# A change to a kernel

A Trainium2 kernel in raw Bass. Each change is traced through the code before it is run; then its result is given, and at the end why.

## The inputs

From the reference program:

~~~python
D_MODEL = 1024
BATCH = 1
SEQ = 256
DEPTH = 2
N_MIXERS = 4
NORM_EPS = 1e-6
Q_BLOCK = 128
ROPE_THETA = 10000.0
FFN_HIDDEN = -(-(8 * D_MODEL // 3) // 256) * 256
HEAD_DIM = 64
NSA_HEADS = D_MODEL // HEAD_DIM
NSA_GROUPS = 4
NSA_CMP_STRIDE = 16
NSA_CMP_LEN = 2 * NSA_CMP_STRIDE
NSA_CMP_HIDDEN = 4 * HEAD_DIM
NSA_SEL_LEN = 64
NSA_N_SEL = 16
NSA_N_LOCAL = 2
NSA_WINDOW = 512
NSA_IN = NSA_HEADS * HEAD_DIM + 6 * NSA_GROUPS * HEAD_DIM + 3 * NSA_HEADS
MLA_HEADS = D_MODEL // 64
MLA_Q_LORA = 3 * D_MODEL // 8
MLA_KV_LORA = D_MODEL // 4
MLA_NOPE = 64
MLA_ROPE = 32
MLA_V = 64
MLA_IN = MLA_Q_LORA + MLA_KV_LORA + MLA_ROPE
RET_HEADS = D_MODEL // 256
RET_QK = 256
RET_V = 2 * RET_QK
RET_CHUNK = 128
RET_IN = 2 * RET_HEADS * RET_QK + 2 * RET_HEADS * RET_V
SSD_INNER = 2 * D_MODEL
SSD_HEADDIM = 64
SSD_HEADS = SSD_INNER // SSD_HEADDIM
SSD_GROUPS = 4
SSD_STATE = 128
SSD_CONV = 4
SSD_CHUNK = 128
SSD_CONV_CH = SSD_INNER + 2 * SSD_GROUPS * SSD_STATE
~~~

The reference program's inputs, by name, type and shape:

~~~text
x: float32 [1, 256, 1024]
c: float32 [1, 1024]
positions: int32 [1, 256]
ada_w: float32 [2, 1024, 6144]
ada_b: float32 [2, 6144]
norm_mix: float32 [2, 1024]
norm_ffn: float32 [2, 1024]
ffn_w_in: float32 [2, 1024, 5632]
ffn_w_out: float32 [2, 2816, 1024]
nsa_w_in: float32 [1, 1024, 2608]
nsa_q_norm: float32 [1, 64]
nsa_k_norm: float32 [1, 3, 64]
nsa_cmp_pe: float32 [1, 2, 32, 64]
nsa_cmp_w1: float32 [1, 2, 2048, 256]
nsa_cmp_w2: float32 [1, 2, 256, 64]
nsa_w_out: float32 [1, 1024, 1024]
mla_w_in: float32 [1, 1024, 672]
mla_q_a_norm: float32 [1, 384]
mla_kv_a_norm: float32 [1, 256]
mla_w_q_b: float32 [1, 384, 1536]
mla_w_kv_b: float32 [1, 256, 2048]
mla_q_norm: float32 [1, 96]
mla_k_norm: float32 [1, 96]
mla_w_out: float32 [1, 1024, 1024]
ret_w_in: float32 [0, 1024, 6144]
ret_gn_w: float32 [0, 2048]
ret_w_out: float32 [0, 2048, 1024]
ssd_w_in: float32 [0, 1024, 5152]
ssd_conv_w: float32 [0, 4, 3072]
ssd_conv_b: float32 [0, 3072]
ssd_dt_bias: float32 [0, 32]
ssd_a_log: float32 [0, 32]
ssd_d: float32 [0, 32]
ssd_norm: float32 [0, 2048]
ssd_w_out: float32 [0, 2048, 1024]
~~~

## The kernel

This version passes the check below. Parts that the changes do not touch are left out, as marked.

~~~python
from contextlib import ExitStack
import numpy as np
import concourse.bass as bass
from concourse import mybir
F32 = mybir.dt.float32
F32R = mybir.dt.float32r
BF16 = mybir.dt.bfloat16
I32 = mybir.dt.int32
ACT = mybir.ActivationFunctionType
ALU = mybir.AluOpType
X = mybir.AxisListType.X
P = 128
S = 256
T = S // P
D = 1024
KD = D // P
EPS = 1e-6
MASKED = -1e30
FLOOR = -1e29
TINY = 1e-30
H = 16
DH = 64
G = 4
R = H // G
STRIDE = 16
CLEN = 32
NCMP = S // STRIDE - 1
CP = 32
CM = CLEN * DH // P
CH = 256
NSA_IN = H * DH + 6 * G * DH + 3 * H
QL, KVL, ROT, NOPE = 384, 256, 32, 64
DQ = NOPE + ROT
MLA_IN = QL + KVL + ROT
FH = 2816
HU = 256
FU = FH // HU
FK = FH // P
# ... lines 39 to 54 left out
IN1 = DOWN0 + FK
# ... lines 56 to 74 left out
def _batches(n, *who):
    TP_EMPTIED.extend(who[i % len(who)] for i in range(n))
    return len(TP_EMPTIED) - n
# ... lines 78 to 88 stand in the diff
T_H1 = _batches(4, "st")
T_CQ = _batches(3, "st")
T_Q1 = _batches(8, "act")
T_K1 = _batches(8, "dve")
# ... lines 93 to 100 left out
def trunk(nc, x_in, c_in, positions, ada_w, ada_b, norm_mix, norm_ffn, ffn_w_in, ffn_w_out,
# ... lines 102 to 105 left out
    with ctx:
        def sb(name, shape, dt, stack=ctx):
            return stack.enter_context(nc.sbuf_tensor(name, shape, dt))
# ... lines 109 to 117 left out
        st_lo = sb("st_lo", [P, KD, S], F32R)
        gate_rows = sb("gate_rows", [P, 2, D], F32)
        scratch = sb("scratch", [P, 2 * D], F32)
        tfull = sb("tfull", [P, 2, 512], F32)
# ... lines 122 to 128 stand in the diff
        ada_cols = sb("ada_cols", [P, NSEG, KD], F32)
        scale_cols = sb("scale_cols", [P, 4, KD], F32)
        nsa_gains = sb("nsa_gains", [P, 4], F32)
        pe_cols = sb("pe_cols", [P, 2, CM], F32)
# ... lines 133 to 135 left out
        k_gain_row = sb("k_gain_row", [P, DQ], F32)
        pos_i = sb("pos_i", [P, T], I32)
        inv = sb("inv", [P, ROT // 2], F32)
        cs = sb("cs", [P, 2, T, ROT // 2], F32)
# ... lines 140 to 170 stand in the diff
            hid_lo = sb("hid_lo", [P, FK * S], F32R, ffn)
            silu_a = sb("silu_a", [P, 2, T, HU], F32, ffn)
            hid = sb("hid", [P, 2, T, HU], F32, ffn)
        mla = ExitStack()
        with mla:
            proj1 = sb("proj1", [P, T, MLA_IN], F32, mla)
# ... lines 177 to 185 stand in the diff
        o1 = q_tok_flat[:, 0:T * D].rearrange("p (t n) -> p t n", t=T)
        prob1 = k_tok_flat[:, 0:9 * P].rearrange("p (b n) -> p b n", b=3)
        prob1_t = k_tok_flat[:, 9 * P:15 * P].rearrange("p (b n) -> p b n", b=2)
# ... lines 189 to 197 left out
        tp_filled = sem("tp_filled")
        tp_empty_act = sem("tp_empty_act")
        tp_empty_dve = sem("tp_empty_dve")
# ... lines 201 to 212 left out
        consts = sem("consts")
# ... lines 214 to 228 left out
        scored = sem("scored")
        maxed = sem("maxed")
        cmp_scored = sem("cmp_scored")
        cmp_maxed = sem("cmp_maxed")
        cmp_exped = sem("cmp_exped")
        cmp_pv = sem("cmp_pv")
        cmp_added = sem("cmp_added")
# ... lines 236 to 238 left out
        pv_empty = sem("pv_empty")
        o_steps = sem("o_steps")
# ... lines 241 to 326 left out
        def _(sp):
# ... lines 328 to 351 left out
            while b < END // 2:
# ... lines 353 to 362 left out
                src, dst = weight_slot(b)
                load(b)
                sp.dma_start(dst, src).then_inc(landed[b % RING], 16)
# ... lines 366 to 376 left out
        def _(pool):
            steps = [0]
            def link(ins):
                steps[0] += 1
                ins.then_inc(pool_step, 1)
                pool.wait_ge(pool_step, steps[0])
# ... lines 383 to 398 left out
            nc.gpsimd.memset(ident_b[:], 0.0)
            nc.gpsimd.memset(tri[:], 0.0)
            nc.gpsimd.memset(v_cmp[:], 0.0)
            link(nc.gpsimd.memset(cmp_mask[:], 0.0))
# ... lines 403 to 411 stand in the diff
                    base=t * P - CLEN + 1, pattern=[[0, H // 2], [-STRIDE, CP]], channel_multiplier=1)
            last.then_inc(consts, 1)
            pool.wait_ge(ada_used, 2 * KD - 4)
            for a in range(2 * KD, 2 * KD + ARING):
                issue(a)
            for seg in range(2, NSEG):
                acc = ada_acc[:, seg % 2, :]
# ... lines 419 to 422 left out
                for kt in range(KD):
# ... lines 424 to 428 left out
                    add = nc.gpsimd.tensor_tensor(acc, acc, chunk, ALU.add)
# ... lines 430 to 434 left out
        def _(act):
            steps = [0]
            made = [0]
            def link(ins):
                steps[0] += 1
                ins.then_inc(act_step, 1)
                act.wait_ge(act_step, steps[0])
            def high(s, i=None, landed_at=None):
# ... lines 443 to 447 left out
                nc.scalar.activation(part_of(w_hi, s), raw_part(s), ACT.Copy).then_inc(hi_ready, 1)
# ... lines 449 to 454 left out
            def squares_of_x(update):
                for t in range(T):
# ... lines 457 to 460 left out
                    nc.scalar.activation(scratch[:, t * D:(t + 1) * D], x[:, t, :], ACT.Square,
                                         accum_out=stat[:, 0, t:t + 1]).then_inc(squares, 1)
            def high_from_tfull(k0, nk, n_scaled):
                act.wait_ge(t_scaled, n_scaled + 1)
                nc.scalar.activation(st_hi[:, k0:k0 + nk, :], tfull[:, n_scaled % 2, 0:nk * S].rearrange(
                    "p (k s) -> p k s", k=nk), ACT.Copy).then_inc(st_high, 1)
            def high_from_tp(batch, dst):
                act.wait_ge(tp_filled, batch + 1)
                nc.scalar.activation(dst, tp[batch % 2][:], ACT.Copy).then_inc(st_high, 1)
            def attention(n_items, item0, tp0, prob_b, prob_tb):
                for n in range(n_items + 2):
                    if n < n_items:
                        m = item0 + n
                        step, r = divmod(n, R)
                        act.wait_ge(maxed, m + 1)
                        if n >= 3:
                            act.wait_ge(tp_filled, tp0 + n - 2)
                        for t in range(T):
                            w = (t + 1) * P
                            c0 = t * P
# ... lines 481 to 487 stand in the diff
                        act.wait_ge(tp_filled, b + 1)
                        nc.scalar.activation(prob_tb[:, (n - 2) % 2, 0:3 * P], tp[b % 2][:, 0:3 * P],
                                             ACT.Copy).then_inc(tp_empty_act, 1)
            def feed_forward(up, down, unit0, tp0):
                def unit(u, i=None):
                    for q in range(4):
                        s = up + 4 * u + 4 + q
                        b = s // 2
                        if q == 2 and (u > 0 or i is not None):
                            batch = tp0 + u - 1
                            act.wait_ge(tp_filled, at(i, batch + 1, 2))
                            nc.scalar.activation(hid_hi[:, bass.ds(at(i, (u - 1) * 512, 1024), 512)],
                                                 tp[batch % 2][:], ACT.Copy).then_inc(st_high, 1)
# ... lines 501 to 525 left out
            with nc.allow_non_contiguous_dma(reason="vectors laid out over partitions"):
                for dst, src in smalls:
                    act.dma_start(dst, src).then_inc(small_in, 16)
# ... lines 529 to 534 left out
            def empty_unit(unit, s_end, dst, c0, n):
                high_to(s_end + 4)
                unit_done(s_end)
                for t in range(T):
                    ev = nc.scalar.activation(dst[:, t, c0:c0 + n], lin[2 * (unit % 2) + t][:, 0:n], ACT.Copy)
                ev.then_inc(unit_empty_act, 1)
            def blocks_high(b):
                act.wait_ge(a_full, b + 1)
                nc.scalar.activation(a_hi[:].rearrange("p m c -> p (m c)"), scratch[:], ACT.Copy).then_inc(a_high, 1)
# ... lines 544 to 551 left out
            for b in range(2):
                act.wait_ge(tp_filled, T_KVC + b + 1)
                nc.scalar.activation(kv_t[:, b, :], tp[(T_KVC + b) % 2][:], ACT.Copy).then_inc(tp_empty_act, 1)
                act.wait_ge(tp_empty_act, b + 1)
                for odd in range(2):
                    src = kv_t[64 * odd:64 * odd + 64, b, :].rearrange("p (j s) -> p j s", j=2)
                    act.dma_start(z[0:64, b, odd::2, :], src).then_inc(z_done, 16)
                    act.dma_start(z[64:128, b, odd::2, 0:S - 1], src[:, :, 1:S]).then_inc(z_done, 16)
# ... lines 560 to 567 left out
            act.wait_ge(tp_filled, T_SC + 1)
            nc.scalar.activation(sc_t, tp[T_SC % 2][:], ACT.Copy).then_inc(tp_empty_act, 1)
# ... lines 570 to 582 stand in the diff
            squares_of_x(4)
            for m in range(4):
# ... lines 585 to 589 left out
            for u in range(2):
# ... lines 591 to 594 left out
                for t in range(T):
                    ev = nc.scalar.activation(proj1[:, t, 512 * u:512 * u + n],
                                              lin[2 * ((U_IN1 + u) % 2) + t][:, 0:n], ACT.Copy)
                ev.then_inc(unit_empty_act, 1)
            act.wait_ge(unit_empty_act, count_before(UNIT_EMPTIED, U_IN1 + 2, "act"))
            for n, (c0, w) in enumerate(((0, QL), (QL, KVL), (QL + KVL, ROT))):
                for t in range(T):
                    at0 = (2 * n + t) * QL if n < 2 else 4 * QL + t * ROT
                    nc.scalar.activation(scratch[:, at0:at0 + w],
                                         proj1[:, t, c0:c0 + w], ACT.Square,
                                         accum_out=stat[:, 0, 2 * n + t:2 * n + t + 1]).then_inc(squares, 1)
            for m, (k0, nk) in enumerate(((0, 2), (2, 1), (3, 2))):
                high_from_tfull(k0, nk, 12 + m)
            for u in range(3):
                high_to(QB1 + 2 * u + 2 + 4)
                unit_done(QB1 + 2 * u + 2)
                for t in range(T):
                    ev = nc.scalar.activation(q_tok[:, t, 512 * u:512 * u + 512],
                                              lin[2 * ((U_QB1 + u) % 2) + t][:], ACT.Copy)
                ev.then_inc(unit_empty_act, 1)
            for u in range(4):
                high_to(KVB1 + u + 1 + 4)
                unit_done(KVB1 + u + 1)
                for t in range(T):
                    kv = lin[2 * ((U_KVB1 + u) % 2) + t][:].rearrange("p (h d) -> p h d", d=2 * DH)
                    nc.scalar.activation(k_tok[:, t, 4 * u:4 * u + 4, 0:NOPE], kv[:, :, 0:NOPE], ACT.Copy)
                    ev = nc.scalar.activation(v_tok[:, t, 4 * u:4 * u + 4, :], kv[:, :, NOPE:], ACT.Copy)
# ... lines 622 to 628 stand in the diff
            attention(H, 2 * H, T_P1, prob1, prob1_t)
            for m in range(4):
# ... lines 631 to 637 left out
        def _(dve):
# ... lines 639 to 642 left out
            def link(ins):
                steps[0] += 1
                ins.then_inc(dve_step, 1)
                dve.wait_ge(dve_step, steps[0])
            def low(s, i=None):
                dve.wait_ge(hi_ready, at(i, s + 1, 8))
                nc.vector.tensor_tensor(part_of(w_lo, s), raw_part(s), part_of(w_hi, s).bitcast(F32),
                                        ALU.subtract).then_inc(lo_ready, 1)
            def low_to(n):
                while made[0] < n:
                    low(made[0])
                    made[0] += 1
            def reciprocal_roots(n, widths):
                c0 = 0
# ... lines 657 to 677 left out
            def scale_and_split(batch, k0, nk, scale, shift):
# ... lines 679 to 681 left out
                for k in range(nk):
                    src = tp[batch % 2][:, k * S:(k + 1) * S]
                    dst = tfull[:, m % 2, k * S:(k + 1) * S]
# ... lines 685 to 692 left out
                nc.vector.tensor_tensor(
                    st_lo[:, k0:k0 + nk, :], tfull[:, m % 2, 0:nk * S].rearrange("p (k s) -> p k s", k=nk),
                    st_hi[:, k0:k0 + nk, :].bitcast(F32), ALU.subtract).then_inc(st_ready, 1)
# ... lines 696 to 699 left out
            def low_from_tp(batch, hi, lo, i=None):
                counts["st"] += 1
                dve.wait_ge(st_high, at(i, counts["st"], 2))
                nc.vector.tensor_tensor(lo, tp[batch % 2][:], hi.bitcast(F32), ALU.subtract).then_inc(st_ready, 1)
# ... lines 704 to 717 left out
            def update_x(unit, s_end, row, n):
                dve.wait_ge(slot_used, s_end)
                for t in range(T):
                    bank = lin[2 * (unit % 2) + t]
                    tmp = scratch[:, (2 * n + t) * 512:(2 * n + t + 1) * 512]
# ... lines 723 to 730 left out
                for t in range(T):
                    tmp = scratch[:, (2 * n + t) * 512:(2 * n + t + 1) * 512]
                    xs = x[:, t, 512 * n:512 * n + 512]
                    nc.vector.tensor_tensor(xs, xs, tmp, ALU.add).then_inc(resid, 1)
# ... lines 735 to 742 stand in the diff
                        dve.wait_ge(scored, m + 1)
                        bank = score[n % 4]
                        nc.vector.tensor_reduce(nmax[:, n % 4, 0:1], bank[:, 0:P], X, ALU.max, negate=True)
                        nc.vector.tensor_reduce(nmax[:, n % 4, 1:2], bank[:, P:3 * P], X, ALU.max,
                                                negate=True).then_inc(maxed, 1)
                    if 2 <= n < n_items + 2 and TP_EMPTIED[tp0 + n - 2] == "dve":
                        b = tp0 + n - 2
# ... lines 750 to 757 stand in the diff
                    for q in range(4):
                        s = up + 4 * u + 4 + q
                        if q == 2 and (u > 0 or i is not None):
                            batch = tp0 + u - 1
                            dve.wait_ge(st_high, at(i, st0 + u, 2))
                            cols = bass.ds(at(i, (u - 1) * 512, 1024), 512)
                            nc.vector.tensor_tensor(hid_lo[:, cols], tp[batch % 2][:],
                                                    hid_hi[:, cols].bitcast(F32),
                                                    ALU.subtract).then_inc(st_ready, 1)
# ... lines 767 to 781 left out
                counts["silu"] = silu0 + T * FU
                made[0] = down + 4
# ... lines 784 to 789 stand in the diff
            pieces, left = [], two_pi
            for bits in (7, 8, 8):
                scale = 2.0 ** (bits - 1 - np.floor(np.log2(left)))
# ... lines 793 to 818 left out
            for a in range(2 * KD):
# ... lines 820 to 826 left out
                nc.vector.scalar_tensor_tensor(ada_acc[:, seg, :], raw_half(a), cond[:, kt:kt + 1],
                                               ada_acc[:, seg, :], ALU.mult, ALU.add).then_inc(ada_used, 1)
# ... lines 829 to 862 left out
            def blocks_low():
# ... lines 864 to 866 left out
                nc.vector.tensor_tensor(a_lo[:].rearrange("p m c -> p (m c)"), scratch[:],
                                        a_hi[:].rearrange("p m c -> p (m c)").bitcast(F32),
                                        ALU.subtract).then_inc(a_ready, 1)
            def scaled_copy(batch, dst, gain):
                dve.wait_ge(tp_filled, batch + 1)
                nc.vector.tensor_scalar(dst, tp[batch % 2][:], gain, None, ALU.mult).then_inc(tp_empty_dve, 1)
            def normed_queries(half_of):
                c0 = half_of * D // 2
# ... lines 875 to 900 left out
            normed_queries(0)
            low_to(28)
# ... lines 903 to 912 stand in the diff
            link(group_norm(kc.unsqueeze(1), 0, 1, DH, scratch[:, DH:2 * DH].unsqueeze(1)))
            reciprocal_roots(1, [(1, DH)])
# ... lines 915 to 917 left out
            for g in range(G):
                ins = nc.vector.tensor_copy(v_cmp[CP * g:CP * g + CP, g, :],
                                            sc[0][CP * g:CP * g + CP, DH:2 * DH])
            ins.then_inc(xn_ready, 1)
            for u in range(4):
# ... lines 923 to 999 stand in the diff
                                st_lo[:, 2 * m:2 * m + 2, :].rearrange("p k s -> p (k s)"))
            output_low(T_O0)
            low_to(OUT0 + 8)
# ... lines 1003 to 1014 left out
            low_to(DOWN0 + FK + 4)
            for n in range(2):
# ... lines 1017 to 1023 stand in the diff
            dve.wait_ge(squares, counts["squares"])
            reciprocal_roots(6, [(2, QL), (2, KVL), (2, ROT)])
            for n, (c0, w) in enumerate(((0, QL), (QL, KVL), (QL + KVL, ROT))):
# ... lines 1027 to 1076 left out
            for t in range(T):
                src = k_tok[:, t, :, 0:NOPE]
                link(nc.vector.tensor_tensor(
                    src, src, stat[:, 3, t * H:(t + 1) * H].unsqueeze(2).broadcast_to([P, H, NOPE]), ALU.mult))
                ins = nc.vector.tensor_tensor(
                    src, src, k_gain_row[:, 0:NOPE].unsqueeze(1).broadcast_to([P, H, NOPE]), ALU.mult)
# ... lines 1083 to 1094 stand in the diff
                for t in range(T):
                    ins = nc.vector.tensor_tensor(og[:, t], ps[:, t], cf[:, t * R:(t + 1) * R].unsqueeze(
                        2).broadcast_to([P, R, DH]), ALU.mult)
                ins.then_inc(pv_empty, 1)
# ... lines 1099 to 1113 left out
        def _(pe):
# ... lines 1115 to 1124 left out
            def emptied(batch):
                who = TP_EMPTIED[batch]
                empty = {"act": tp_empty_act, "dve": tp_empty_dve, "st": st_ready}[who]
                return empty, count_before(TP_EMPTIED, batch + 1, who)
            def wait_tp(batch):
                if batch >= 2:
                    pe.wait_ge(*emptied(batch - 2))
            def transposes(batch, pieces, rows=P):
                wait_tp(batch)
                for n, src in enumerate(pieces):
                    ins = nc.tensor.transpose(tp[batch % 2][0:rows, n * P:(n + 1) * P], src, ident[:])
                ins.then_inc(tp_filled, 1)
# ... lines 1137 to 1184 left out
            def reduce_row(seg):
                wait_acc(seg)
                for n in range(2):
# ... lines 1188 to 1204 stand in the diff
                        transposes(tp0 + i, [prob_b[:, i % 3, j * P:(j + 1) * P] for j in range(3)])
                    if n >= 3:
                        i = n - 3
                        step, r = divmod(i, R)
                        pe.wait_ge(*emptied(tp0 + i))
                        if r == 0 and step >= 2:
                            pe.wait_ge(pv_empty, step0 + step - 1)
                        bank = lin[step % 2]
                        pt = prob_tb[:, i % 2, :]
                        nc.tensor.matmul(bank[:, r * DH:(r + 1) * DH], pt[:, 0:P], v_of(i, 0),
                                         start=True, stop=True)
                        lo = (R + r) * DH
                        nc.tensor.matmul(bank[:, lo:lo + DH], pt[:, P:2 * P], v_of(i, 0), start=True, stop=False)
                        ins = nc.tensor.matmul(bank[:, lo:lo + DH], pt[:, 2 * P:3 * P], v_of(i, 1),
                                               start=False, stop=True)
                        if r == R - 1:
                            ins.then_inc(pv_done, 1)
            def feed_forward(up, down, unit0, tp0, tp_h, up_reduce=(), down_reduce=lambda: None):
# ... lines 1223 to 1239 left out
                def hidden(u, i=None):
                    batch = tp0 + u
# ... lines 1242 to 1259 left out
                for k in range(FK):
# ... lines 1261 to 1263 left out
                    for t in range(T):
                        c0 = k * S + t * P
# ... lines 1266 to 1288 left out
            for b in range(2):
                c0 = 1024 + 256 * b
# ... lines 1291 to 1299 left out
            pe.wait_ge(*emptied(T_SC))
# ... lines 1301 to 1316 left out
            next_tokens()
            transposes(T_KC, [scratch[:, 2 * DH:4 * DH]])
# ... lines 1319 to 1368 stand in the diff
            reduce_columns(4)
            reduce_row(5)
# ... lines 1371 to 1376 left out
            unit(U_IN1, IN1, FOUR, 512, stationary, st_wait(stationary_number(T_H1)))
# ... lines 1378 to 1384 left out
            pe.wait_ge(*emptied(T_CQ + 1))
            for u in range(3):
                unit(U_QB1 + u, QB1 + 2 * u, [[0, 1], [2]], 512, stationary)
            pe.wait_ge(*emptied(T_CQ + 2))
# ... lines 1389 to 1399 left out
            pe.wait_ge(*emptied(T_K1 - 1))
            pe.wait_ge(*emptied(T_P1 - 1))
# ... lines 1402 to 1406 left out
            pe.wait_ge(pv_empty, 8 + 4)
# ... lines 1408 to 1431 left out
~~~

## The check

Each version is built for the chip and then run in the instruction-level simulator with its race detector on. The run must end, and the outputs must be finite and agree with the reference within bounds. A version can fail by a data race, a semaphore race, a deadlock, NaN or inf, wrong values, a read of memory that it has not written, or a refusal by the build. The simulator fills memory that was never written with NaN and refuses most reads of bytes that still belong to an earlier tile.

## Change 1, to the kernel above

~~~diff
--- before.py
+++ after.py
@@ -78,11 +78,11 @@
 T_H0 = _batches(4, "st")
 T_KVC = _batches(2, "act")
 T_SC = _batches(1, "act")
-T_K = _batches(4, "dve")
+T_K = _batches(4, "act")
 T_Q = _batches(4, "dve")
 T_KC = _batches(1, "dve")
+T_PC = _batches(2, "act")
 T_P0 = _batches(2 * H, "act", "dve")
-T_PC = _batches(2, "act")
 T_O0 = _batches(4, "st")
 T_HF0 = _batches(4, "st")
 T_HID0 = _batches(FU, "st")
@@ -122,7 +122,7 @@
         ident = sb("ident", [P, P], F32)
         ident_b = sb("ident_b", [P, P], BF16)
         ones = sb("ones", [P, P], F32)
-        tri = sb("tri", [P, 3, P], BF16)
+        tri = sb("tri", [P, P], BF16)
         cmp_mask = sb("cmp_mask", [P, T, H // 2 * CP], BF16)
         cond = sb("cond", [P, KD], F32)
         gain_cols = sb("gain_cols", [P, 4, KD], F32)
@@ -140,31 +140,35 @@
         trig = sb("trig", [P, 3, T * ROT // 2], F32)
         stat = sb("stat", [P, 8, 32], F32)
         nmax = sb("nmax", [P, 4, 2], F32)
-        sums = sb("sums", [P, 2, T * R], F32)
+        sums = sb("sums", [P, 4, T * R], F32)
         coef = sb("coef", [P, 3, T * R], F32)
         lin = [ctx.enter_context(nc.psum_tensor(f"lin{n}", [P, 512], F32)) for n in range(4)]
         tp = [ctx.enter_context(nc.psum_tensor(f"tp{n}", [P, 512], F32)) for n in range(2)]
         sc = [ctx.enter_context(nc.psum_tensor(f"sc{n}", [P, 512], F32)) for n in range(2)]
         score = [sc[0], sc[1], lin[2], lin[3]]
+        CMP_BANKS = [lin[2], lin[3], lin[0], lin[1]]
         nsa = ExitStack()
         with nsa:
             proj = sb("proj", [P, T, NSA_IN], F32, nsa)
             kdup_o = sb("kdup_o", [P, 2, T * G * 2 * DH], F32, nsa)
             q_t = sb("q_t", [P, H // 2, S], F32, nsa)
-            k_t = sb("k_t", [P, 2, G, S], F32, nsa)
+            k_even = sb("k_even", [P, 2, G, S], F32, nsa)
             z = sb("z", [P, 2, G, S], F32, nsa)
-            a_hi = sb("a_hi", [P, CM, G * CP], F32R, nsa)
             a_lo = sb("a_lo", [P, CM, G * CP], F32R, nsa)
-            kc_t = sb("kc_t", [P, P], F32, nsa)
+            kc_t = sb("kc_t", [P, 2, G, CP], F32, nsa)
             gates = sb("gates", [P, T, 3 * H], F32, nsa)
             v_cmp = sb("v_cmp", [P, G, DH], F32, nsa)
             cstat = sb("cstat", [P, 3, H], F32, nsa)
+            compression = ExitStack()
+            with compression:
+                a_hi = sb("a_hi", [P, CM, G * CP], F32R, compression)
+            k_odd = sb("k_odd", [P, 2, G, S], F32, nsa)
+            k_t = [k_even, k_odd]
         z_flat = z[:].rearrange("p b g s -> p (b g s)")
         prob = z_flat[:, 0:9 * P].rearrange("p (b n) -> p b n", b=3)
         prob_t = z_flat[:, 9 * P:15 * P].rearrange("p (b n) -> p b n", b=2)
-        probc_t = z_flat[:, 0:2 * 512].rearrange("p (b n) -> p b n", b=2)
+        probc_t = scratch[:, 0:2 * 512].rearrange("p (b n) -> p b n", b=2)
         sc_t = z_flat[:, 3 * 512:4 * 512]
-        kv_t = k_t[:, :, 0:2, :].rearrange("p b g s -> p b (g s)")
         ffn = ExitStack()
         with ffn:
             hid_hi = sb("hid_hi", [P, FK * S], F32R, ffn)
@@ -177,9 +181,11 @@
             q_tok = sb("q_tok", [P, T, H * DQ], F32, mla)
             k_tok = sb("k_tok", [P, T, H, DQ], F32, mla)
             v_tok = sb("v_tok", [P, T, H, DH], F32, mla)
-            q1_t = sb("q1_t", [DQ, H, S], F32, mla)
-            k1_t = sb("k1_t", [DQ, H, S], F32, mla)
-        qsq = q_t[:].rearrange("p k s -> p (k s)")
+            q1_t = sb("q1_t", [P, H, S], F32, mla)
+            k1_t = sb("k1_t", [P, H, S], F32, mla)
+        q_flat = q_t[:].rearrange("p k s -> p (k s)")
+        qsq = q_flat[:, 0:1024]
+        kv_t = q_flat[:, 1024:2048].rearrange("p (b n) -> p b n", b=2)
         o0 = kdup_o[:, :, :].rearrange("p t n -> p (t n)").rearrange("p (t n) -> p t n", t=T)
         q_tok_flat = q_tok[:, :, :].rearrange("p t n -> p (t n)")
         k_tok_flat = k_tok[:, :, :, :].rearrange("p t h d -> p (t h d)")
@@ -403,9 +409,8 @@
             for t in (ident, ident_b):
                 nc.gpsimd.affine_select(out=t[:], in_=t[:], compare_op=ALU.not_equal, fill=1.0, base=0,
                                         pattern=[[-1, P]], channel_multiplier=1)
-            for n in (0, 2):
-                nc.gpsimd.affine_select(out=tri[:, n, :], in_=tri[:, n, :], compare_op=ALU.is_ge, fill=MASKED,
-                                        base=0, pattern=[[-1, P]], channel_multiplier=1)
+            nc.gpsimd.affine_select(out=tri[:], in_=tri[:], compare_op=ALU.is_ge, fill=MASKED,
+                                    base=0, pattern=[[-1, P]], channel_multiplier=1)
             for t in range(T):
                 last = nc.gpsimd.affine_select(
                     out=cmp_mask[:, t, :], in_=cmp_mask[:, t, :], compare_op=ALU.is_ge, fill=MASKED,
@@ -481,7 +486,7 @@
                             e = nc.scalar.activation(
                                 prob_b[:, n % 3, c0:c0 + w], score[n % 4][:, c0:c0 + w], ACT.Exp,
                                 bias=nmax[:, n % 4, t:t + 1],
-                                accum_out=sums[:, step % 2, t * R + r:t * R + r + 1])
+                                accum_out=sums[:, step % 4, t * R + r:t * R + r + 1])
                         e.then_inc(exped, 1)
                     if n >= 2 and TP_EMPTIED[tp0 + n - 2] == "act":
                         b = tp0 + n - 2
@@ -570,13 +575,23 @@
             empty_unit(U_GATE, GATE0 + 2, proj, 2560, 48)
             act.wait_ge(unit_empty_act, 8)
             nc.scalar.activation(gates[:], proj[:, :, 2560:2608], ACT.Exp, scale=-1.0).then_inc(gate_exp, 1)
-            for odd in range(2):
-                act.wait_ge(cmp_maxed, odd + 1)
-                nc.scalar.activation(tfull[:, odd, :], tfull[:, odd, :], ACT.Exp).then_inc(cmp_exped, 1)
+            for b in range(2):
+                for m in range(2):
+                    batch = T_K + 2 * b + m
+                    act.wait_ge(tp_filled, batch + 1)
+                    for u in range(2):
+                        half_p = slice(64 * u, 64 * u + 64)
+                        ev = nc.scalar.activation(
+                            k_t[u][half_p, b, 2 * m:2 * m + 2, :].rearrange("p g s -> p (g s)"),
+                            tp[batch % 2][half_p, :], ACT.Copy, scale=nsa_gains[half_p, 2 + b:3 + b])
+                    ev.then_inc(tp_empty_act, 1)
+            for t in range(T):
+                act.wait_ge(cmp_maxed, t + 1)
+                nc.scalar.activation(tfull[:, t, :], tfull[:, t, :], ACT.Exp).then_inc(cmp_exped, 1)
+            for t in range(T):
+                act.wait_ge(tp_filled, T_PC + t + 1)
+                nc.scalar.activation(probc_t[:, t, :], tp[(T_PC + t) % 2][:], ACT.Copy).then_inc(tp_empty_act, 1)
             attention(2 * H, 0, T_P0, prob, prob_t)
-            for odd in range(2):
-                act.wait_ge(tp_filled, T_PC + odd + 1)
-                nc.scalar.activation(probc_t[:, odd, :], tp[(T_PC + odd) % 2][:], ACT.Copy).then_inc(tp_empty_act, 1)
             for m in range(4):
                 high_from_tp(T_O0 + m, st_hi[:, 2 * m:2 * m + 2, :].rearrange("p k s -> p (k s)"))
             high_to(OUT0 + 8 + 4)
@@ -622,7 +637,7 @@
                 ev.then_inc(unit_empty_act, 1)
             for j in range(8):
                 act.wait_ge(tp_filled, T_Q1 + j + 1)
-                nc.scalar.activation(q1_t[:, 2 * j:2 * j + 2, :].rearrange("p h s -> p (h s)"),
+                nc.scalar.activation(q1_t[0:DQ, 2 * j:2 * j + 2, :].rearrange("p h s -> p (h s)"),
                                      tp[(T_Q1 + j) % 2][0:DQ, :], ACT.Copy,
                                      scale=float(DQ ** -0.5)).then_inc(tp_empty_act, 1)
             act.wait_ge(tp_filled, T_P1)
@@ -735,8 +750,10 @@
             def group_norm(src, n_cols, groups, width, squares_buf):
                 link(nc.vector.tensor_tensor(squares_buf, src, src, ALU.mult))
                 return nc.vector.tensor_reduce(stat[:, 0, n_cols:n_cols + groups], squares_buf, X, ALU.add)
-            def attention(n_items, tp0, prob_tb, emit_step):
-                for n in range(n_items + 4):
+            def attention(n_items, tp0, prob_tb, emit_step, finish_step=lambda k: None,
+                          before=lambda n: None):
+                for n in range(n_items + R + 3):
+                    before(n)
                     if n < n_items:
                         m = counts["item"]
                         counts["item"] += 1
@@ -750,8 +767,10 @@
                         dve.wait_ge(tp_filled, b + 1)
                         nc.vector.tensor_copy(prob_tb[:, (n - 2) % 2, 0:3 * P],
                                               tp[b % 2][:, 0:3 * P]).then_inc(tp_empty_dve, 1)
-                    if n >= R + 3 and n % R == R - 1:
-                        emit_step((n - R - 3) // R)
+                    if n >= 2 * R and n % R == 0:
+                        emit_step(n // R - 2)
+                    if n >= 2 * R + 2 and n % R == 2:
+                        finish_step(n // R - 2)
             def feed_forward(up, down, unit0, tp0, at_end=()):
                 st0 = counts["st"]
                 def unit(u, i=None):
@@ -784,6 +803,9 @@
                 low_to(down + 5)
                 counts["st"] = st0 + FU - 1
                 low_from_tp(tp0 + FU - 1, hid_hi[:, (FU - 1) * 512:FU * 512], hid_lo[:, (FU - 1) * 512:FU * 512])
+            nc.vector.memset(k_even[64:128], 0.0)
+            nc.vector.memset(kc_t[64:128, 0], 0.0)
+            nc.vector.memset(kc_t[0:64, 1], 0.0)
             dve.wait_ge(cond_landed, 32)
             dve.wait_ge(inv_ready, 1)
             two_pi = 2 * np.pi
@@ -903,10 +925,7 @@
             low_to(30)
             dve.wait_ge(unit_empty_act, 7)
             normed_queries(1)
-            for b in range(2):
-                for u in range(2):
-                    scaled_copy(T_K + 2 * b + u, k_t[:, b, 2 * u:2 * u + 2, :].rearrange("p g s -> p (g s)"),
-                                nsa_gains[:, 2 + b:3 + b])
+            nc.vector.memset(k_odd[0:64], 0.0)
             dve.wait_ge(cmp_out, 1)
             kc = scratch[:, 0:DH]
             link(nc.vector.tensor_copy(kc, sc[0][:, 0:DH]))
@@ -923,77 +942,77 @@
                 scaled_copy(T_Q + u, q_t[:, 2 * u:2 * u + 2, :].rearrange("p k s -> p (k s)"),
                             nsa_gains[:, 0:1])
             dve.wait_ge(tp_filled, T_KC + 1)
-            nc.vector.tensor_scalar(kc_t[:], tp[T_KC % 2][:, 0:P], nsa_gains[:, 1:2], None,
-                                    ALU.mult).then_inc(tp_empty_dve, 1)
+            for u in range(2):
+                half_p = slice(64 * u, 64 * u + 64)
+                ins = nc.vector.tensor_scalar(kc_t[half_p, u].rearrange("p g c -> p (g c)"),
+                                              tp[T_KC % 2][half_p, 0:P], nsa_gains[half_p, 1:2], None, ALU.mult)
+            ins.then_inc(tp_empty_dve, 1)
             ada_row(2, 0)
             ada_columns(3)
+            for t in range(T):
+                dve.wait_ge(cmp_scored, t + 1)
+                s4 = lin[t][:].rearrange("p (h c) -> p h c", c=CP)
+                mx = cstat[:, t, :]
+                link(nc.vector.tensor_reduce(mx, s4, X, ALU.max))
+                link(nc.vector.tensor_scalar(mx, mx, FLOOR, None, ALU.max))
+                nc.vector.tensor_tensor(tfull[:, t, :].rearrange("p (h c) -> p h c", c=CP), s4,
+                                        mx.unsqueeze(2).broadcast_to([P, H, CP]),
+                                        ALU.subtract).then_inc(cmp_maxed, 1)
             dve.wait_ge(gate_exp, 1)
             link(nc.vector.tensor_scalar(gates[:], gates[:], 1.0, None, ALU.add))
             link(nc.vector.reciprocal(gates[:], gates[:]))
-            gate_view = gates[:].rearrange("p t (g r u b) -> p t r g u b", g=G, u=2, b=3)
-            for odd in range(2):
-                dve.wait_ge(cmp_scored, odd + 1)
-                s4 = lin[odd][:].rearrange("p (h c) -> p h c", c=CP)
-                mx = cstat[:, odd, :]
-                link(nc.vector.tensor_reduce(mx, s4, X, ALU.max))
-                link(nc.vector.tensor_scalar(mx, mx, FLOOR, None, ALU.max))
-                nc.vector.tensor_tensor(tfull[:, odd, :].rearrange("p (h c) -> p h c", c=CP), s4,
-                                        mx.unsqueeze(2).broadcast_to([P, H, CP]),
-                                        ALU.subtract).then_inc(cmp_maxed, 1)
+            gate_view = gates[:].rearrange("p t (g r u b) -> p t r u g b", g=G, u=2, b=3)
             def compressed_weights():
-                for odd in range(2):
-                    dve.wait_ge(cmp_exped, odd + 1)
-                    cf = cstat[:, odd, :]
-                    link(nc.vector.tensor_reduce(cf, tfull[:, odd, :].rearrange("p (h c) -> p h c", c=CP), X,
+                for t in range(T):
+                    dve.wait_ge(cmp_exped, t + 1)
+                    cf = cstat[:, t, :]
+                    link(nc.vector.tensor_reduce(cf, tfull[:, t, :].rearrange("p (h c) -> p h c", c=CP), X,
                                                  ALU.add))
                     link(nc.vector.tensor_scalar(cf, cf, TINY, None, ALU.max))
                     link(nc.vector.reciprocal(cf, cf))
-                    for t in range(T):
-                        cf3 = cf[:, t * 8:t * 8 + 8].rearrange("p (r g) -> p r g", g=G)
-                        link(nc.vector.tensor_tensor(cf3, cf3, gate_view[:, t, :, :, odd, 0], ALU.mult))
+                    cf4 = cf.rearrange("p (r u g) -> p r u g", r=2, u=2)
+                    link(nc.vector.tensor_tensor(cf4, cf4, gate_view[:, t, :, :, :, 0], ALU.mult))
+            def compressed_output(n):
+                if n != 2:
+                    return
+                compressed_weights()
+                for t in range(T):
+                    o_view = o0[:, t, :].rearrange("p (g r u d) -> p r u g d", g=G, u=2, d=DH)
+                    for pair in range(2):
+                        bank = CMP_BANKS[2 * t + pair]
+                        dve.wait_ge(cmp_pv, 2 * t + pair + 1)
+                        for u in range(2):
+                            j = 2 * pair + u
+                            cf = cstat[:, t, j * G:(j + 1) * G]
+                            ins = nc.vector.tensor_tensor(
+                                o_view[:, pair, u], bank[:, u * 256:(u + 1) * 256].rearrange(
+                                    "p (g d) -> p g d", g=G),
+                                cf.unsqueeze(2).broadcast_to([P, G, DH]), ALU.mult)
+                        ins.then_inc(cmp_added, 1)
+                dve.wait_ge(cmp_added, 4)
             def nsa_step(k):
                 g, b = divmod(k, 2)
                 cf = coef[:, 0, :]
                 dve.wait_ge(pv_done, k + 1)
-                link(nc.vector.tensor_scalar(cf, sums[:, k % 2, :], TINY, None, ALU.max))
+                link(nc.vector.tensor_scalar(cf, sums[:, k % 4, :], TINY, None, ALU.max))
                 link(nc.vector.reciprocal(cf, cf))
                 gv = gates[:].rearrange("p t (h b) -> p t h b", b=3)[:, :, R * g:R * g + R, 1 + b]
                 cf3 = cf.rearrange("p (t r) -> p t r", t=T)
                 link(nc.vector.tensor_tensor(cf3, cf3, gv, ALU.mult))
-                og = o0[:, :, 256 * g:256 * g + 256]
                 tmp = scratch[:, 512 * (k % 4):512 * (k % 4) + 512]
                 nc.vector.tensor_tensor(tmp.rearrange("p (h d) -> p h d", d=DH),
                                         lin[k % 2][:].rearrange("p (h d) -> p h d", d=DH),
                                         cf.unsqueeze(2).broadcast_to([P, T * R, DH]),
                                         ALU.mult).then_inc(pv_empty, 1)
-                if b == 1:
-                    dve.wait_ge(pv_empty, k + 1)
-                    sel = scratch[:, 512 * ((k - 1) % 4):512 * ((k - 1) % 4) + 512]
-                    link(nc.vector.tensor_tensor(og, sel.rearrange("p (t n) -> p t n", t=T),
-                                                 tmp.rearrange("p (t n) -> p t n", t=T), ALU.add))
-                if k == 0:
-                    compressed_weights()
-            attention(2 * H, T_P0, prob_t, nsa_step)
-            for odd in range(2):
-                dve.wait_ge(cmp_pv, odd + 1)
-                for j in range(4):
-                    t, pair = divmod(j, 2)
-                    cf = cstat[:, odd, j * G:(j + 1) * G]
-                    src = score[2 * odd + t][:, pair * 256:(pair + 1) * 256].rearrange(
-                        "p (g d) -> p g d", g=G)
-                    tmp = scratch[:, 1024 * odd + 256 * j:1024 * odd + 256 * j + 256].rearrange(
-                        "p (g d) -> p g d", g=G)
-                    ins = nc.vector.tensor_tensor(tmp, src, cf.unsqueeze(2).broadcast_to([P, G, DH]), ALU.mult)
-                link(ins)
-                for t in range(T):
-                    dst = o0[:, t, :].rearrange("p (g r u d) -> p r g u d", g=G, u=2, d=DH)
-                    for pair in range(2):
-                        j = 2 * t + pair
-                        tmp = scratch[:, 1024 * odd + 256 * j:1024 * odd + 256 * j + 256].rearrange(
-                            "p (g d) -> p g d", g=G)
-                        d = dst[:, pair, :, odd, :]
-                        ins = nc.vector.tensor_tensor(d, d, tmp, ALU.add)
-                ins.then_inc(o_steps, 1)
+            def nsa_add(k):
+                g = k // 2
+                og = o0[:, :, 256 * g:256 * g + 256]
+                tmp = scratch[:, 512 * (k % 4):512 * (k % 4) + 512]
+                dve.wait_ge(pv_empty, k + 1)
+                nc.vector.tensor_tensor(og, og, tmp.rearrange("p (t n) -> p t n", t=T),
+                                        ALU.add).then_inc(o_steps, 1)
+                dve.wait_ge(o_steps, k + 1)
+            attention(2 * H, T_P0, prob_t, nsa_step, nsa_add, compressed_output)
             def output_low(batch0):
                 for m in range(4):
                     low_from_tp(batch0 + m, st_hi[:, 2 * m:2 * m + 2, :].rearrange("p k s -> p (k s)"),
@@ -1017,7 +1036,10 @@
                 update_x(U_DOWN0 + n, DOWN0 + FK, 1, n)
             normalise_x()
             modulation(2, 7)
+            nc.vector.memset(q1_t[DQ:P], 0.0)
             modulated(2, T_H1, 6)
+            low_to(IN1 + 4)
+            nc.vector.memset(k1_t[DQ:P], 0.0)
             low_to(QB1)
             ada_columns(10)
             counts["squares"] += 6
@@ -1083,12 +1105,12 @@
             ins.then_inc(xn_ready, 1)
             for j in range(8):
                 dve.wait_ge(tp_filled, T_K1 + j + 1)
-                nc.vector.tensor_copy(k1_t[:, 2 * j:2 * j + 2, :].rearrange("p h s -> p (h s)"),
+                nc.vector.tensor_copy(k1_t[0:DQ, 2 * j:2 * j + 2, :].rearrange("p h s -> p (h s)"),
                                       tp[(T_K1 + j) % 2][0:DQ, :]).then_inc(tp_empty_dve, 1)
             def mla_step(k):
                 cf = coef[:, 0, :]
                 dve.wait_ge(pv_done, 8 + k + 1)
-                link(nc.vector.tensor_scalar(cf, sums[:, k % 2, :], TINY, None, ALU.max))
+                link(nc.vector.tensor_scalar(cf, sums[:, k % 4, :], TINY, None, ALU.max))
                 link(nc.vector.reciprocal(cf, cf))
                 og = o1[:, :, 256 * k:256 * k + 256].rearrange("p t (r d) -> p t r d", d=DH)
                 ps = lin[k % 2][:].rearrange("p (t r d) -> p t r d", t=T, d=DH)
@@ -1188,17 +1210,21 @@
                     ins = nc.tensor.matmul(sc[n][:], ones[:], ada_acc[:, seg % 2, 512 * n:512 * n + 512],
                                            start=True, stop=True)
                 ins.then_inc(ada_red, 1)
-            def attention(n_items, item0, tp0, step0, q_of, k_of, v_of, prob_b, prob_tb):
+            def attention(n_items, item0, tp0, step0, q_of, k_of, v_of, prob_b, prob_tb,
+                          before=lambda n: None):
                 for n in range(n_items + 3):
+                    before(n)
                     if n < n_items:
                         if n >= 4:
                             pe.wait_ge(exped, item0 + n - 3)
                         bank = score[n % 4]
-                        nc.tensor.matmul(bank[:, 0:3 * P], ident_b[:], tri[:].rearrange("p a b -> p (a b)"),
-                                         start=True, stop=False)
-                        nc.tensor.matmul(bank[:, 0:P], q_of(n, 0), k_of(n, 1), start=False, stop=False)
-                        nc.tensor.matmul(bank[:, P:3 * P], q_of(n, 1), k_of(n, 2), start=False,
-                                         stop=True).then_inc(scored, 1)
+                        for t in range(T):
+                            w = (t + 1) * P
+                            nc.tensor.matmul(bank[:, t * P:t * P + w], q_of(n, t), k_of(n, t + 1),
+                                             start=True, stop=False)
+                            ins = nc.tensor.matmul(bank[:, 2 * t * P:(2 * t + 1) * P], ident_b[:], tri[:],
+                                                   start=False, stop=True)
+                        ins.then_inc(scored, 1)
                     if 2 <= n < n_items + 2:
                         i = n - 2
                         pe.wait_ge(exped, item0 + i + 1)
@@ -1319,50 +1345,50 @@
             reduce_row(2)
             reduce_columns(3)
             pe.wait_ge(*emptied(T_KC))
-            for odd in range(2):
-                nc.tensor.matmul(lin[odd][:], ident_b[:], cmp_mask[:].rearrange("p t c -> p (t c)"),
+            for t in range(T):
+                nc.tensor.matmul(lin[t][:].rearrange("p (u c) -> p u c", u=2), ident_b[:],
+                                 cmp_mask[:, t, :].unsqueeze(1).broadcast_to([P, 2, H // 2 * CP]),
                                  start=True, stop=False)
-                for t in range(T):
-                    for pair in range(R // 2):
-                        for g in range(G):
-                            c0 = ((t * 2 + pair) * G + g) * CP
-                            ins = nc.tensor.matmul(
-                                lin[odd][:, c0:c0 + CP],
-                                q_t[64 * odd:64 * odd + 64, 2 * g + pair, t * P:(t + 1) * P],
-                                kc_t[64 * odd:64 * odd + 64, g * CP:(g + 1) * CP], start=False,
-                                stop=(c0 == 512 - CP))
+                out_view = lin[t][:].rearrange("p (r u g c) -> p r u g c", r=2, u=2, g=G)
+                for pair in range(R // 2):
+                    for g in range(G):
+                        ins = nc.tensor.matmul(out_view[:, pair, :, g, :],
+                                               q_t[:, 2 * g + pair, t * P:(t + 1) * P], kc_t[:, :, g, :],
+                                               start=False, stop=(pair == 1 and g == G - 1))
                 ins.then_inc(cmp_scored, 1)
-            pe.wait_ge(cmp_maxed, 2)
             pe.wait_ge(ada_out, 4)
+            def compressed_values(n):
+                if n == 2:
+                    for t in range(T):
+                        pe.wait_ge(cmp_exped, t + 1)
+                        transposes(T_PC + t, [tfull[:, t, j * P:(j + 1) * P] for j in range(4)])
+                    for j in range(8):
+                        t, pair, u = j // 4, j // 2 % 2, j % 2
+                        if j % 4 == 0:
+                            pe.wait_ge(*emptied(T_PC + t))
+                        ins = nc.tensor.matmul(CMP_BANKS[j // 2][:, u * 256:(u + 1) * 256],
+                                               probc_t[:, t, (j % 4) * P:(j % 4 + 1) * P],
+                                               v_cmp[:].rearrange("p g d -> p (g d)"), start=True, stop=True)
+                        if u == 1:
+                            ins.then_inc(cmp_pv, 1)
+                if n in (2, 3):
+                    pe.wait_ge(cmp_added, n - 1 if n == 2 else 4)
             def item_head(n):
                 step, r = divmod(n, R)
                 g, b = divmod(step, 2)
                 return g, b, R * g + r
             def nsa_q(n, t):
                 g, b, h = item_head(n)
-                p0 = 64 * (h % 2)
-                return q_t[p0:p0 + 64, h // 2, t * P:(t + 1) * P]
+                return q_t[:, h // 2, t * P:(t + 1) * P]
             def nsa_k(n, tiles):
                 g, b, h = item_head(n)
-                p0 = 64 * (h % 2)
-                return k_t[p0:p0 + 64, b, g, 0:tiles * P]
+                return k_t[h % 2][:, b, g, 0:tiles * P]
             def nsa_v(n, t):
                 g, b, h = item_head(n)
                 c0 = 1792 + 512 * b + g * DH
                 return proj[:, t, c0:c0 + DH]
-            attention(2 * H, 0, T_P0, 0, nsa_q, nsa_k, nsa_v, prob, prob_t)
-            pe.wait_ge(cmp_exped, 2)
-            for odd in range(2):
-                transposes(T_PC + odd, [tfull[:, odd, j * P:(j + 1) * P] for j in range(4)])
-            for odd in range(2):
-                pe.wait_ge(*emptied(T_PC + odd))
-                for j in range(4):
-                    t, pair = divmod(j, 2)
-                    ins = nc.tensor.matmul(score[2 * odd + t][:, pair * 256:(pair + 1) * 256],
-                                           probc_t[:, odd, j * P:(j + 1) * P],
-                                           v_cmp[:].rearrange("p g d -> p (g d)"), start=True, stop=True)
-                ins.then_inc(cmp_pv, 1)
-            pe.wait_ge(o_steps, 2)
+            attention(2 * H, 0, T_P0, 0, nsa_q, nsa_k, nsa_v, prob, prob_t, compressed_values)
+            pe.wait_ge(o_steps, 8)
             transposed_o(T_O0, o0)
             unit(U_OUT0, OUT0, FOUR, 512, stationary, st_wait(stationary_number(T_O0)))
             unit(U_OUT0 + 1, OUT0 + 4, FOUR, 512, stationary)
~~~

### Trace

1. Hunks in order.
- Batch table: T_K goes to "act", T_PC moves ahead of T_P0.
- Tiles: tri is [P, P], sums has 4 slots, CMP_BANKS is new, k_t becomes k_even/k_odd, k_odd sits on a_hi's freed bytes, kc_t is [P,2,G,CP], probc_t moves to scratch, kv_t to the upper half of q_t, qsq shrinks to 1024, q1_t/k1_t take 128 partitions.
- Pool: one affine_select on tri.
- ACT: sums slot, T_K evacuation, T_PC evacuation before attention, q1_t[0:DQ].
- DVE: loop length, emit and finish points, memsets, T_K removed, kc_t halves, compressed output at n=2, nsa_add, k1_t.
- PE: score groups, compressed scores per t, compressed_values at n=2 and 3, full-partition operands, o_steps 8.

2. Space. tri goes from 768 to 256 bytes, sums from 64 to 128, kc_t from 512 to 1024. k_odd is 2·4·256·4 = 8192 bytes, the same as a_hi (16·128·4). Net growth is 64 bytes against an unprinted total. q1_t and k1_t cost the same per partition as before, because fewer partitions still reserve the bytes on all 128.

3. k_odd over a_hi. `nc.vector.memset(k_odd[0:64], 0.0)` comes before `dve.wait_ge(cmp_out, 1)`. Could PE still be reading a_hi? The printed guard just ahead is `dve.wait_ge(unit_empty_act, 7)`; the gate is number 8. The six input units and two compression hidden units would make eight, so seven would cover both hidden products, but those lines are left out. ACT's writes to k_odd[64:128] follow `act.wait_ge(tp_filled, T_SC + 1)`, which follows the hidden matmuls. DVE's own reads in blocks_low are earlier on its queue, with `link` waits on dve_step between. No printed line shows a race.

4. Who writes every byte of k_t? k_even[64:128] and k_odd[0:64] are memset. ACT writes k_t[u][64u:64u+64, b, 2m:2m+2, :] for b, m in 0..1, covering all four groups. kdup held each key twice over partitions, so both halves of tp are valid. nsa_k gives k_t[h % 2][:, b, g], and the zero half cancels the other head of the pair in q_t. The sum equals the old 64-row product. Each scale operand starts on the same partition as its input.

5. T_K on ACT. PE's T_K+2 waits for ACT to empty T_K+0, and ACT reaches that after `empty_unit(U_GATE, ...)`. If PE ran the gate unit after T_K+2 this would lock. PE's placement of the gate lies in omitted lines, so it is not guessed at. The later chain closes: T_Q and T_KC remain on DVE, in batch order.

6. kv_t in q_flat[:, 1024:2048]. The DMAs into z read it; the next writer is DVE's T_Q copy. DVE reads z for the blocks before that, so it must already have waited on z_done. qsq takes T·512 = 1024 columns per half of the queries, which fits below kv_t. The body of normed_queries is omitted.

7. Compressed scores. lin[t] is (r u g c) = 2·2·4·32 = 512 columns. The mask broadcast is [P,2,256] with start=True. The output view for pair, g is [P,2,32] with step 128 between u, and the operand is kc_t[:, :, g, :]. kc_t[0:64,0] and kc_t[64:128,1] are written from tp, the other two blocks are memset. Head 4g+2·pair+u lies in q_t column block 2g+pair, half u. The heads match. gate_view is permuted to (r u g), as cf4 is.

8. Compressed values at n=2. PE has issued scores 0 and 1 into sc[0], sc[1] only. It waits cmp_exped, then transposes T_PC (after T_Q+3 and T_KC are emptied). ACT copies to scratch before its attention loop, so no cycle arises there. Eight matmuls fill lin[2], lin[3], lin[0], lin[1]. Does lin[0] still hold unread scores? cmp_exped follows cmp_maxed, which follows DVE's last read of both banks. The gate evacuation precedes cmp_exped on ACT as well. Two start=True matmuls share each bank, and by the Trainium skill's PSUM page a start clears bits, not data, and neither output accumulates.

9. Reuse of those banks. cmp_added counts 1 for lin[2], 2 for lin[3], 3 and 4 for lin[0], lin[1]. Item 2 writes lin[2] after `n - 1` = 1. Item 3 and the first PV write after 4. DVE reaches compressed_output after scored 2, which PE has already given, and all four cmp_pv need nothing from DVE. No deadlock. The removed cmp_maxed wait is covered by cmp_exped.

10. scratch. ACT writes probc_t after the T_PC transposes, later than T_KC's read of scratch[:, 128:256]. nsa_step 0 overwrites columns 0:512 only after DVE waited cmp_pv 4. prob and prob_t in z no longer meet probc_t.

11. Score groups. For t=0 q·k opens [0:128] and tri adds to [0:128]. For t=1 start=True clears the bank's bits, with group 0 already finished; [128:384] is written, then tri adds to [256:384], the diagonal block. The mask lands where the old three-block tri had it.

12. DVE loop, 32 items: range(39). Emit at n = 8, 12, ..., 36 gives k = 0..7; finish at n = 10, ..., 38 gives 0..7. For 16 items range(23) emits at 8, 12, 16, 20: four steps. PE at n=11 (item 8) needs pv_empty 1; DVE emits it at n=8, needing scored 9 and pv_done 1 (PE n=6). Middle: PE n=4s+3 needs step s-2, emitted at DVE n=4s. It holds to the last step.

13. sums. Step k is read at n=4k+8; ACT's step k+4 starts at item 4k+16 behind maxed for that item. Four slots suffice, and both consumers use `k % 4`. The tmp slot for k is added two items later, before reuse.

14. o0. Compressed output assigns every head, covered by `dve.wait_ge(cmp_added, 4)`; each nsa_add waits pv_empty k+1, then o_steps k+1. kdup_o was last read by T_K's transposes, earlier than cmp_pv. PE's wait of 8 matches eight adds.

15. MLA memsets. q1_t spans about bytes 38144–54528 of the shared region, over hid_lo, silu_a and hid. update_x waited slot_used DOWN0+FK, so PE's reads are over. k1_t lies past ffn, over dead nsa tiles. `low_to(IN1 + 4)` equals the earlier low_to(DOWN0+FK+4), a no-op. Rows 96:128 are zero in both operands, so widening is harmless, whatever the omitted accessors slice.

16. Weighing. No printed line fails. The riskiest new access is the write of CMP_BANKS during attention; `pe.wait_ge(cmp_exped, t + 1)` closes it before, and the cmp_added waits after. What remains open is the place of the gate unit on PE and the last a_hi read, both in omitted lines. The forecast is a pass.

Verdict before the run: it passes the check (chance of passing: 80 in 100).

### Result

The version passed the check.

## Why change 1 passed

A near version was refused by the build:

~~~text
AssertionError: ran out of SBUF while allocating tensor a_lo (dt.float32r[128, 16, 128]); need 8192B, have 4576B (base=224768, top=229344)
  line 1442, in kernel: trunk(nc, *args)
  line 158, in trunk: a_lo = sb("a_lo", [P, CM, G * CP], F32R, nsa)
  line 108, in sb: return stack.enter_context(nc.sbuf_tensor(name, shape, dt))
~~~

From that version to this one (the hunks that bear on the fault; 14 others are left out):

~~~diff
--- before.py
+++ after.py
@@ -141,5 +141,5 @@
         stat = sb("stat", [P, 8, 32], F32)
         nmax = sb("nmax", [P, 4, 2], F32)
-        sums = sb("sums", [P, 2, T * R], F32)
+        sums = sb("sums", [P, 4, T * R], F32)
         coef = sb("coef", [P, 3, T * R], F32)
         lin = [ctx.enter_context(nc.psum_tensor(f"lin{n}", [P, 512], F32)) for n in range(4)]
@@ -153,7 +153,6 @@
             kdup_o = sb("kdup_o", [P, 2, T * G * 2 * DH], F32, nsa)
             q_t = sb("q_t", [P, H // 2, S], F32, nsa)
-            k_t = sb("k_t", [P, 2, 2, G, S], F32, nsa)
+            k_even = sb("k_even", [P, 2, G, S], F32, nsa)
             z = sb("z", [P, 2, G, S], F32, nsa)
-            a_hi = sb("a_hi", [P, CM, G * CP], F32R, nsa)
             a_lo = sb("a_lo", [P, CM, G * CP], F32R, nsa)
             kc_t = sb("kc_t", [P, 2, G, CP], F32, nsa)
@@ -161,4 +160,9 @@
             v_cmp = sb("v_cmp", [P, G, DH], F32, nsa)
             cstat = sb("cstat", [P, 3, H], F32, nsa)
+            compression = ExitStack()
+            with compression:
+                a_hi = sb("a_hi", [P, CM, G * CP], F32R, compression)
+            k_odd = sb("k_odd", [P, 2, G, S], F32, nsa)
+            k_t = [k_even, k_odd]
         z_flat = z[:].rearrange("p b g s -> p (b g s)")
         prob = z_flat[:, 0:9 * P].rearrange("p (b n) -> p b n", b=3)
@@ -919,4 +926,5 @@
             dve.wait_ge(unit_empty_act, 7)
             normed_queries(1)
+            nc.vector.memset(k_odd[0:64], 0.0)
             dve.wait_ge(cmp_out, 1)
             kc = scratch[:, 0:DH]
~~~

The place most easily broken is SBUF space. The zero-padded keys need two tiles of 2·4·256·4 = 8192 bytes. The near version held them in one `k_t` of 16384 bytes, with `a_hi` and `a_lo` (8192 each) live beside it. Its message: `a_lo` needs 8192B and has 4576B. After `a_lo` still come `kc_t` 1024, `gates` 384, `v_cmp` 1024 and `cstat` 192, so 10816 bytes were wanted and 6240 were missing.

This version allocates `a_hi` inside `with compression:` and `k_odd` after it. The stack has closed, so both take the same 8192 bytes. That saving, less 64 for the larger `sums`, leaves about 1888 bytes, padding aside. The rule, that a closed stack frees its bytes, comes from the code and the passing build.

Sharing makes order matter. `nc.vector.memset(k_odd[0:64], 0.0)` follows `dve.wait_ge(unit_empty_act, 7)`, and ACT's writes to `k_odd` follow `act.wait_ge(tp_filled, T_SC + 1)`. Likely these put the last PE reads of `a_hi` first; the units' order is left out, and the race detector reported nothing.

The trace in hindsight. The forecast was right. Step 2 decided it: `k_odd` equals `a_hi` in size and net growth is 64 bytes. It left the total unprinted; the near message now allows one, about 1888 bytes spare. Step 3 asked the right question about the shared bytes. Step 3's count of units, step 5's place of the gate unit on PE, and step 6's wait on `z_done` and body of `normed_queries` rested on left-out lines; step 4's doubled keys rested on the name `kdup_o`. The pass settles in the simulator that there is no deadlock and no reported race there. A chip was not run. Step 16 named `CMP_BANKS` as the riskiest access; the near run shows that space was at least as tight.

To carry over. When zero-padding an operand doubles a tile, add up what is live at the peak, and if a new tile takes a freed tile's bytes, find the wait that puts the old tile's last reader before each first write, memset included.
